# A change to a kernel

A Trainium2 kernel in raw Bass. Each change is traced through the code before it is run; then its result is given, and at the end why.

## The inputs

From the reference program:

~~~python
D_MODEL = 1024
BATCH = 1
SEQ = 256
DEPTH = 2
CHUNK = 64
Q_BLOCK = 128
PLE_DIM = 256
D_FF = 2816
CONV_DIM = 512
CONV_GROUPS = 8
CONV_K = 3
N_HEADS = 8
NOPE_DIM = 128
ROPE_DIM = 64
V_DIM = 128
Q_LORA = 384
KV_LORA = 256
ROPE_THETA = 10000.0
EPS = 1e-6
QK_DIM = NOPE_DIM + ROPE_DIM
ATTN_SCALE = QK_DIM ** -0.5
IN_SPLITS = (CONV_DIM, CONV_DIM, CONV_DIM, Q_LORA, KV_LORA, ROPE_DIM, D_MODEL, D_MODEL)
IN_COLS = sum(IN_SPLITS)
GLA_HEADS = 4
GLA_DK = D_MODEL // 2 // GLA_HEADS
GLA_DV = D_MODEL // GLA_HEADS
GLA_GATE_RANK = 16
GLA_TAU = 16.0
GLA_CHUNK = 64
NSA_HEADS = 16
NSA_GROUPS = 4
NSA_HPG = NSA_HEADS // NSA_GROUPS
NSA_HEAD_DIM = D_MODEL // NSA_HEADS
CMP_BLOCK = 32
CMP_STRIDE = 16
CMP_HIDDEN = 256
SLC_BLOCK = 64
SLC_TOP_N = 16
WINDOW = 512
ROPE_THETA_2 = 500000.0
ROT_DIM = NSA_HEAD_DIM // 4
N_EXPERTS = 16
N_EXPERT_GROUPS = 4
EXPERTS_PER_GROUP = N_EXPERTS // N_EXPERT_GROUPS
TOP_K = 2
D_FF_EXPERT = D_MODEL // 4
DN_ALPHA = (2 * DEPTH) ** 0.25
def setup_inputs(seed=0):
    out = dict(first_inputs(seed))
    for name, value in second_inputs(seed + 1).items():
        if name != "x":
            out[name + "_2"] = value
    return out
def setup_inputs(seed=0):
    import zlib
    import numpy as np
    out = dict(_drawn_inputs(seed))
    spreads = {}
    factors = {'nsa_cmp_pe_2': 2.721}
    for name, (base, spread) in spreads.items():
        noise = np.random.default_rng([zlib.crc32(name.encode()), seed]).standard_normal(out[name].shape)
        drawn = base * np.exp(spread * noise) if base else spread * noise
        out[name] = __import__('jax').numpy.asarray(drawn.astype(out[name].dtype))
    for name, factor in factors.items():
        out[name] = (out[name] * factor).astype(out[name].dtype)
    return out
~~~

## The kernel

This version passes the check below. Parts that the changes do not touch are left out, as marked.

~~~python
import math
from contextlib import ExitStack, contextmanager
import numpy as np
import concourse.bass as bass
from concourse import mybir
F32 = mybir.dt.float32
F32R = mybir.dt.float32r
BF16 = mybir.dt.bfloat16
I32 = mybir.dt.int32
ALU = mybir.AluOpType
ACT = mybir.ActivationFunctionType
AX = mybir.AxisListType
P = 128
T = 256
TT = T // P
D = 1024
KD = D // P
DEPTH = 2
# ... lines 19 to 24 left out
EPS, LN_EPS = 1e-6, 1e-5
GH, GDK, GDV, GRANK, GTAU = 4, 128, 256, 16, 16.0
# ... lines 27 to 32 left out
NE, EG = 16, 4
ALPHA = (2 * DEPTH) ** 0.25
# ... lines 35 to 39 left out
SIDE = 256
FF_TRIPS = DFF // SIDE
HB = DFF // P
PER_UNIT = UNIT // P
LAST_IN_UNIT = [[b for b in range(KD) if (HB * b + HB - 1) // PER_UNIT == u] for u in range(FF_TRIPS)]
SLOT = 32
SPARE = T // SLOT - 1
# ... lines 47 to 57 left out
PIECES = [(0, 2), (2, 4), (4, 6), (6, 8)]
# ... lines 59 to 114 left out
    seen = end[None, None, :] <= pos[:, :, None]
# ... lines 116 to 123 left out
    more = np.where(g[None, :, None] < g[:, None, None], SLOT * np.arange(1, SPARE + 1)[None, None], 4.0 * T)
# ... lines 125 to 145 left out
    units = []
# ... lines 147 to 153 left out
        half = ROPE // 2
# ... lines 155 to 198 left out
        for half in range(2):
# ... lines 200 to 241 left out
    def more(self, sem, n=1, tag=""):
        key = sem.name + tag
        self.count[key] = self.count.get(key, 0) + n
        return self.at(sem, tag)
    def at(self, sem, tag=""):
# ... lines 247 to 255 left out
        before = dict(self.count)
# ... lines 257 to 264 left out
def two_blocks(nc, per_trip, stream, expert_sets, consts, masks, smalls, x_in, p_in, pos_in, out):
    n_units = stream.shape[0]
    with ExitStack() as ctx:
        def sb(name, shape, dt=F32):
            return ctx.enter_context(nc.sbuf_tensor(name, shape, dt))
        def sem(name):
            return ctx.enter_context(nc.semaphore(name))
# ... lines 272 to 294 left out
        y_hi, y_lo = y_both[:, 0], y_both[:, 1]
# ... lines 296 to 301 left out
        psa = ctx.enter_context(nc.psum_tensor("psa", [P, 4, 512], F32))
        psd = ctx.enter_context(nc.psum_tensor("psd", [P, 4, 512], F32))
        def psa_of(bank):
            return psa[:, bank, :]
# ... lines 306 to 315 left out
        def const(name):
            o, n = CONST_AT[name]
            return cst[:, o:o + n]
        def small(name):
            o, n = SMALL_AT[name]
            return sml[:, o:o + n]
# ... lines 322 to 324 left out
        ident, ones = const("ident"), const("ones")
# ... lines 326 to 401 left out
        n_tok = x32[:].rearrange("p k t -> p (k t)").rearrange("p (a d) -> p a d", a=TT)
        parts_bn = stats[:, 0:48].rearrange("p (a j s) -> p a j s", a=TT, s=6)
        tok_mv = stats[:, 48:52].rearrange("p (a s) -> p a s", s=2)
        tok_rstd, tok_shift = stats[:, 52:54], stats[:, 54:56]
        rms_by_token = stats[:, 56:58]
        turn_psd = [psd_of(b) for b in range(4)]
# ... lines 408 to 440 left out
        unit_done = sem("unit_done")
# ... lines 442 to 457 left out
        x_ready = sem("x_ready")
# ... lines 459 to 486 left out
        moments_known = sem("moments_known")
        tok_rstd_ready = sem("tok_rstd_ready")
        shift_ready = sem("shift_ready")
        first_normal, second_normal = sem("first_normal"), sem("second_normal")
# ... lines 491 to 496 stand in the diff
        gates_ready, gates_out = sem("gates_ready"), sem("gates_out")
        mix_known = sem("mix_known")
        runs_known = sem("runs_known")
        act_copied, dve_copied = sem("act_copied"), sem("dve_copied")
# ... lines 501 to 506 left out
        quad_out, moe_hid_copied = sem("quad_out"), sem("moe_hid_copied")
        moe_out, moe_out_hi, moe_out_lo = sem("moe_out"), sem("moe_out_hi"), sem("moe_out_lo")
        stored = sem("stored")
        block = ctx.enter_context(nc.Block())
        def pair(bank):
            return psa[:, bank, :].rearrange("p (a t) -> p a t", a=2)
        def projected(tt, half):
            return psa[:, 2 * half:2 * half + 2, tt * T:tt * T + T]
        def scattered(tt, half):
            return scatter_banks[2 * half + tt].rearrange("p (a t) -> p a t", a=2)
        def normal(tt, half):
            return n_tok[:, tt, 512 * half:512 * half + 512].rearrange("p (a t) -> p a t", a=2)
        def hidden_banks(trip):
            return (psd, psa)[trip % 2]
        def output_bank(b):
            return (psa, psd)[b // 4][:, b % 4, :]
        def four(half, acc=psa):
            return acc[:, 2 * half:2 * half + 2, :].rearrange("p a (b t) -> p (a b) t", b=2)
        @block.sync
        def _(sp):
            seen = Seen("sp", per_trip)
            n = DEPTH * LAYER_COLS
            for dst, src in ((sml[:, 0:n], smalls[:, 0:n]), (h[:], x_in)):
                sp.dma_start(dst, src).then_inc(stream_in, 16)
            ring = [0]
            def fetch(at):
                s = ring[0] % SLOTS
                ring[0] += 1
                for c, landed in zip(UNIT_HALVES, (raw_full[s], raw_rest[s])):
                    sp.wait_ge(lo_done, seen.more(lo_done))
                    sp.dma_start(raw[:, s, c], stream[at, :, c]).then_inc(landed, 16)
            def experts(units_before, layer):
                for n in range(SETS):
                    place = n % PLACES
                    if n == 0:
                        sp.wait_ge(lo_done, 2 * (SLOTS + units_before))
                    elif n == 1:
                        sp.wait_ge(unit_done, SLOTS + units_before)
                    elif n >= PLACES:
                        sp.wait_ge(set_done, layer * SETS + n - PLACES + 1)
                    sp.dma_start(moe_w[:, EG * place:EG * place + EG, :].rearrange("p g c -> p (g c)"),
                                 expert_sets[layer * SETS + n]).then_inc(set_in[place], 16)
            dense = n_units - NSA_UNITS
            with seen.loop(sp, "units", dense // SLOTS) as i:
# ... lines 551 to 553 left out
                fetch(j)
            experts(dense, 0)
            sp.wait_ge(set_done, SETS - 2)
            ring[0] += 1
            for j in range(NSA_UNITS):
# ... lines 559 to 566 stand in the diff
        def _(pool):
            n = DEPTH * LAYER_COLS
            pool.wait_ge(stream_in, 32)
            pool.dma_start(cst[:], consts).then_inc(consts_in, 16)
            for dst, src in ((sml[:, n:], smalls[:, n:]), (masks32, masks), (pos1, pos_in), (p_all, p_in)):
# ... lines 572 to 610 left out
        def _(act):
# ... lines 612 to 614 left out
            def step(ins):
                ins.then_inc(act_step, 1)
                act.wait_ge(act_step, seen.more(act_step))
            def split_hi():
# ... lines 619 to 621 left out
                act.wait_ge(unit_done, seen.more(unit_done, tag="slot"))
# ... lines 623 to 649 left out
            def logs_and_powers():
                act.preload_act_table_set("natural_log_exp_and_others")
            def inverse_root(mean_square, features=D, eps=EPS):
# ... lines 653 to 655 left out
                act.activation(rstd[:], rstd[:], ACT.Exp, scale=-0.5).then_inc(rstd_ready, 1)
            def token_norm(i, z, banks, split=False):
                logs_and_powers()
                act.wait_ge(moments_known, seen.more(moments_known))
                step(act.activation(tok_rstd, tok_mv[:, :, 1], ACT.Ln, bias=LN_EPS / ALPHA ** 2))
                act.activation(tok_rstd, tok_rstd, ACT.Exp, scale=-0.5).then_inc(tok_rstd_ready, 1)
                act.wait_ge(shift_ready, seen.more(shift_ready))
                for tt in range(TT):
                    act.activation(normal(tt, 1), z(tt, 1), ACT.Identity, scale=tok_rstd[:, tt:tt + 1],
                                   bias=tok_shift[:, tt:tt + 1]).then_inc(second_normal, 1)
                if i % 2 == 0:
                    act.preload_act_table(ACT.Sigmoid)
                def scale_and_shift(pair_of):
                    act.wait_ge(turned, seen.more(turned, 2))
                    for k in (2 * pair_of, 2 * pair_of + 1):
                        c = i * KD + k
                        ins = act.activation(h[:, k, :], banks[pair_of][:, (k % 2) * T:(k % 2) * T + T], ACT.Identity,
                                             scale=small("ln_g")[:, c:c + 1], bias=small("ln_b")[:, c:c + 1])
                    ins.then_inc(odd_normed, 1)
                    shifted = seen.more(odd_normed)
                    if split:
                        act.wait_ge(odd_normed, shifted)
                def high(j):
                    lo, hi = PIECES[j]
                    act.activation(x_hi[:, lo:hi, :], h[:, lo:hi, :], ACT.Copy).then_inc(xh_ready, 1)
                if not split:
                    scale_and_shift(1)
                    scale_and_shift(3)
                    return
                for j in (0, 2):
                    act.wait_ge(even_normed, seen.more(even_normed))
# ... lines 687 to 692 stand in the diff
                        split_hi()
                    done = seen.more(unit_done, tag="result")
                    if after is not None:
                        act.wait_ge(unit_done, done)
                        after(j)
            def feed_forward(gains, to, ahead=False):
                split_hi()
                inverse_root(psa[:, 3, 0:T])
                act.preload_act_table(ACT.Silu)
                for i in range(FF_TRIPS):
                    acc = hidden_banks(i)
                    act.wait_ge(unit_done, seen.more(unit_done, tag="result"))
# ... lines 705 to 710 left out
                    act.wait_ge(unit_done, seen.more(unit_done, tag="result"))
# ... lines 712 to 724 left out
            def moe(last):
# ... lines 726 to 730 left out
                def silu(i):
# ... lines 732 to 738 left out
                    act.activation(moe_gate[:, q, :], run_banks[e % 2][q][:, 0:SIDE], ACT.Silu).then_inc(moe_silu, 1)
# ... lines 740 to 759 left out
                act.wait_ge(logits_out, seen.more(logits_out))
# ... lines 761 to 793 left out
            def attention(items, probs, probs_t):
                act.preload_act_table(ACT.Exp)
                for t in range(items + 4):
# ... lines 797 to 799 left out
                    if t < items:
                        act.wait_ge(nmax_ready, seen.more(nmax_ready))
                        b = 8 * (t % 4)
                        act.activation(probs[:, t % 3, 0:P], masked[:, t % 4, 0:P], ACT.Exp,
                                       bias=stats[:, b + 2:b + 3], scale=-1.0, accum_out=stats[:, b + 4:b + 5])
                        act.activation(probs[:, t % 3, P:384], masked[:, t % 4, P:384], ACT.Exp,
                                       bias=stats[:, b + 3:b + 4], scale=-1.0,
# ... lines 807 to 815 left out
            for l in range(DEPTH):
# ... lines 817 to 837 left out
                act.activation(g_conv, g_conv, ACT.Sigmoid).then_inc(act_out, 1)
# ... lines 839 to 841 left out
                act.activation(g_mla, g_mla, ACT.Sigmoid).then_inc(act_out, 1)
# ... lines 843 to 854 left out
                units(2, lambda j: act.activation(g_mla[:, 4 * j:4 * j + 4, :], four(j), ACT.Copy).then_inc(gate_out, 1),
                      ahead=1)
# ... lines 857 to 859 left out
                for j in range(4):
# ... lines 861 to 864 left out
                    act.activation(gj, gj, ACT.Sigmoid).then_inc(gate_out, 1)
# ... lines 866 to 880 left out
            act.activation(gla_t, gla_t, ACT.Ln, bias=1.0).then_inc(act_out, 1)
# ... lines 882 to 885 left out
            act.activation(gla_kend, gla_t, ACT.Exp, scale=1.0 / GTAU).then_inc(act_out, 1)
# ... lines 887 to 891 left out
            def head_deviations(half):
                act.wait_ge(stat_done, seen.more(stat_done))
                rs = gla_rs[:, 2 * half:2 * half + 2, :]
                step(act.activation(rs, psd[:, half, :].rearrange("p (b t) -> p b t", b=2), ACT.Ln,
                                    bias=LN_EPS, scale=1.0 / GDV))
                act.activation(rs, rs, ACT.Exp, bias=-math.log(ALPHA), scale=-0.5).then_inc(rstd_ready, 1)
            logs_and_powers()
# ... lines 899 to 901 left out
                if i == 2:
                    head_deviations(0)
            split_x(PIECES[0:2], x32, y_hi)
            head_deviations(1)
# ... lines 906 to 913 stand in the diff
            for a in range(2):
                units(1)
                act.wait_ge(x32_ready, seen.more(x32_ready))
                for i0 in (0, 8):
                    act.activation(by_block(y_hi, a)[:, i0:i0 + 8, 0:60].rearrange("p i (c g) -> p i c g", g=NG),
                                   block_tokens(a, i0), ACT.Copy)
                act.activation(by_block(y_hi, a)[:, :, 60:62], pe_both, ACT.Copy).then_inc(xh_ready, 1)
            units(2)
            act.wait_ge(pe_to_act, seen.more(pe_to_act))
            act.activation(nsa_gates, psd[:, 0, 0:96].rearrange("p (a c) -> p a c", a=2),
                           ACT.Sigmoid).then_inc(mix_known, 1)
# ... lines 925 to 930 left out
            act.activation(nsa_p, nsa_s, ACT.Exp).then_inc(act_out, 1)
# ... lines 932 to 934 left out
            def nsa_exp(t):
                act.wait_ge(nmax_ready, seen.more(nmax_ready))
                act.activation(nsa_probs[:, t % 4, 0:P], nsa_masked[:, t % 4, 0:P], ACT.Exp,
                               bias=nsa_top[:, t % 4, 0:1], scale=-1.0, accum_out=nsa_den[:, t % 4, 0:1])
                act.activation(nsa_probs[:, t % 4, P:384], nsa_masked[:, t % 4, P:384], ACT.Exp,
                               bias=nsa_top[:, t % 4, 1:2], scale=-1.0,
# ... lines 941 to 943 left out
            act.wait_ge(unit_done, seen.more(unit_done, tag="result"))
# ... lines 945 to 950 left out
            for t in range(0, items + 6, 2):
# ... lines 952 to 957 left out
                if t >= 8 and t % 4 == 0:
                    i = (t - 8) // 4
                    act.wait_ge(o_summed, seen.more(o_summed))
                    act.activation(y_hi[:, i, :], psd[:, 2 + i % 2, 0:T], ACT.Copy).then_inc(xh_ready, 1)
                if 0 <= t - 2 < items:
                    act.wait_ge(t_done, seen.more(t_done))
# ... lines 964 to 970 stand in the diff
        def _(dve):
            seen = Seen("dve", per_trip)
            seen.more(unit_done, SLOTS, "result")
            ring = [0]
            def step(ins):
                ins.then_inc(dve_step, 1)
                dve.wait_ge(dve_step, seen.more(dve_step))
            def mark(signal):
                dve.drain().then_inc(signal, 1)
            def settle():
                dve.drain()
            def split_lo():
                s = ring[0] % SLOTS
                ring[0] += 1
                for c in UNIT_HALVES:
                    dve.wait_ge(hi_done, seen.more(hi_done))
                    dve.tensor_tensor(w_lo[:, s, c], raw[:, s, c], w_hi[:, s, c], ALU.subtract).then_inc(lo_done, 1)
            def split_lo_half(half):
                s, c = ring[0] % SLOTS, UNIT_HALVES[half]
                dve.wait_ge(hi_done, seen.more(hi_done))
                dve.tensor_tensor(w_lo[:, s, c], raw[:, s, c], w_hi[:, s, c], ALU.subtract).then_inc(lo_done, 1)
                ring[0] += half
            def split_x(pieces, src, hi, lo, to=0):
                for a, b in pieces:
                    dve.wait_ge(xh_ready, seen.more(xh_ready))
                    dve.tensor_tensor(lo[:, to + a:to + b, :], src[:, a:b, :], hi[:, to + a:to + b, :],
                                      ALU.subtract).then_inc(x_ready, 1)
            def operand_lo(j, gains, to):
# ... lines 999 to 1003 left out
                ins.then_inc(x_ready, 1)
# ... lines 1005 to 1012 left out
            def moments_of(banks_of_piece, j):
                for tt, bank in banks_of_piece:
                    dve.bn_stats(parts_bn[:, tt, j, :], bank)
            def token_norm(i, z, banks, chunks, split=False):
                settle()
                for tt in range(TT):
                    ins = dve.bn_aggr(tok_mv[:, tt, :], parts_bn[:, tt, 0:chunks, :])
                ins.then_inc(moments_known, 1)
                dve.wait_ge(tok_rstd_ready, seen.more(tok_rstd_ready))
                dve.scalar_tensor_tensor(tok_shift, tok_mv[:, :, 0], -1.0, tok_rstd, ALU.mult,
                                         ALU.mult).then_inc(shift_ready, 1)
                for tt in range(TT):
                    dve.tensor_scalar(normal(tt, 0), z(tt, 0), tok_mv[:, tt, 0:1], tok_rstd[:, tt:tt + 1],
                                      ALU.subtract, ALU.mult).then_inc(first_normal, 1)
                g, b = small("ln_g"), small("ln_b")
                for pair_of in (0, 2):
                    dve.wait_ge(turned, seen.more(turned))
                    seen.more(turned)
                    for k in (2 * pair_of, 2 * pair_of + 1):
                        c = i * KD + k
                        ins = dve.tensor_scalar(h[:, k, :], banks[pair_of][:, (k % 2) * T:(k % 2) * T + T],
                                                g[:, c:c + 1], b[:, c:c + 1], ALU.mult, ALU.add)
                    ins.then_inc(even_normed, 1)
                if split:
                    settle()
                    split_x(PIECES, h, x_hi, x_lo)
            def units(n, after, early=False, ahead=None):
                for j in range(n):
                    late_split = early and j == n - 1
                    if not late_split and (ahead is None or j < ahead):
                        split_lo()
                    done = seen.more(unit_done, tag="result")
                    if after is not None:
                        settle()
                        dve.wait_ge(unit_done, done)
                        ins = after(j)
                        if ins is not None:
                            ins.then_inc(evac, 1)
                    if late_split:
                        split_lo()
# ... lines 1053 to 1058 left out
            def feed_forward(gains, to, ahead=False):
# ... lines 1060 to 1080 left out
                def output(b):
# ... lines 1082 to 1085 left out
                    bank, hb = output_bank(b), h[:, b, :]
# ... lines 1087 to 1090 left out
                piece = None
                for u in range(FF_TRIPS):
# ... lines 1093 to 1097 left out
                    if piece is not None:
# ... lines 1099 to 1101 left out
                        piece = None
                    for b in LAST_IN_UNIT[u]:
                        if b % 2 == 1:
                            piece = b // 2
# ... lines 1106 to 1144 left out
            for l in range(DEPTH):
# ... lines 1146 to 1150 left out
                first, second = slice(0, P // 2), slice(P // 2, P)
# ... lines 1152 to 1255 left out
                def residual(j):
                    hj = h[:, 2 * j:2 * j + 2, :]
                    dve.tensor_tensor(hj, hj, pair(j), ALU.add).then_inc(norm_in, 1)
                    if j > 0:
                        operand_lo(j - 1, gain("ffn2"), (y_hi, y_lo))
# ... lines 1261 to 1329 left out
            dve.tensor_tensor(gla_t.rearrange(by_chunk, c=CHUNK),
                              b_c[:, :, CHUNK - 1:CHUNK].broadcast_to([P, n_c, CHUNK]), b_c,
                              ALU.subtract).then_inc(for_act, 1)
# ... lines 1333 to 1383 left out
            def two_heads_normed(half):
                settle()
                wait_rstd()
                for i in (2 * half, 2 * half + 1):
                    for k in range(*PIECES[i]):
                        ins = dve.scalar_tensor_tensor(x32[:, k, :], x32[:, k, :], small("gla_g")[:, k % 2:k % 2 + 1],
# ... lines 1390 to 1393 left out
                dve.tensor_tensor(x32[:, 2 * i:2 * i + 2, :], pair(i), gla_r[:, 2 * i:2 * i + 2, :],
                                  ALU.mult).then_inc(heads_read, 1)
                if i == 2:
                    two_heads_normed(0)
# ... lines 1398 to 1408 stand in the diff
                    v = v.unsqueeze(3) if mine else v.unsqueeze(2)
                    return v.broadcast_to([P, n_x, EG, EG])
                full = slice(0, n_x * EG * EG)
                gt, ge = (t[:, full].rearrange("p (x j i) -> p x j i", j=EG, i=EG) for t in (r_gt, r_ge))
                dve.tensor_tensor(ge, at(score, False), at(score, True), ALU.is_ge)
                step(dve.tensor_tensor(gt, at(score, False), at(score, True), ALU.is_gt))
                lower = const("lower").bitcast(I32).unsqueeze(1).broadcast_to([P, n_x, EG * EG])
# ... lines 1416 to 1418 left out
            def moe(last):
                by_token = "p (a e) -> p a e"
                x_e = "p (x e) -> p x e"
                def tokens_lo(half):
                    c = slice(512 * half, 512 * half + 512)
# ... lines 1424 to 1428 left out
                def hidden(i):
# ... lines 1430 to 1433 left out
                    dve.scalar_tensor_tensor(moe_side[:, q, :], moe_gate[:, q, :], slot_gates[:, q, e:e + 1],
                                             run_banks[e % 2][q][:, SIDE:2 * SIDE], ALU.mult, ALU.mult).then_inc(moe_hid, 1)
# ... lines 1436 to 1443 left out
                def out_lo(half):
                    c = slice(512 * half, 512 * half + 512)
                    for q in range(QUADS):
                        dve.wait_ge(moe_out_hi, seen.more(moe_out_hi))
                        dve.tensor_tensor(y_l[:, q, c], run_banks[half][q], y_h[:, q, c].bitcast(F32),
                                          ALU.subtract).then_inc(moe_out_lo, 1)
                def moments(half):
                    for tt in range(TT):
                        dve.wait_ge(z_done, seen.more(z_done))
                        moments_of([(tt, scatter_banks[2 * half + tt])], half)
                dve.wait_ge(scores_ready, seen.more(scores_ready))
                bias = small("b_router").unsqueeze(1).broadcast_to([P, TT, NE])
# ... lines 1456 to 1463 left out
                step(dve.tensor_tensor(r_place, const("places").rearrange("p (n g) -> p n g", n=2).unsqueeze(2).broadcast_to(
                    [P, 2, TT, EG]), win.unsqueeze(1).broadcast_to([P, 2, TT, EG]), ALU.mult))
# ... lines 1466 to 1630 left out
            dve.tensor_tensor(rows_s, rows_s, top.unsqueeze(2).broadcast_to([P, nrow, 16]),
                              ALU.subtract).then_inc(for_act, 1)
# ... lines 1633 to 1653 left out
            def nsa_scale(t):
                i, branch, side_of = t // 4, t % 4 // 2, t % 2
# ... lines 1656 to 1660 left out
            for t in range(0, items + 6, 2):
# ... lines 1662 to 1664 left out
                if t == 0:
                    split_lo()
# ... lines 1667 to 1674 left out
                    nsa_scale(t)
                if t >= 8 and t % 4 == 0:
                    i = (t - 8) // 4
                    dve.wait_ge(xh_ready, seen.more(xh_ready))
# ... lines 1679 to 1686 stand in the diff
        def _(pe):
            seen = Seen("pe", per_trip)
            seen.more(lo_done, 2 * SLOTS)
            ring = [0]
            pending = []
            def take():
                s = ring[0] % SLOTS
                ring[0] += 1
                pe.wait_ge(lo_done, seen.more(lo_done, 2))
                return s
            def settle(leave=0):
                while len(pending) > leave:
                    signal = pending.pop(0)
                    pe.wait_ge(signal, seen.more(signal))
            def product(out, w, x, first, last, weights_move=False):
                (wh, wl), (xh, xl) = w, x
                for n, (a, b) in enumerate(((wh, xh), (wh, xl), (wl, xh))):
                    lhs, rhs = (b, a) if weights_move else (a, b)
                    ins = pe.matmul(out, lhs, rhs, start=first and n == 0, stop=last and n == 2,
                                    skip_group_check=True)
                return ins
            def parts(s, a, b):
                return w_hi[:, s, a:b], w_lo[:, s, a:b]
            def by_pieces(s, outs, x, ready):
                for piece in PIECES:
                    pe.wait_ge(ready, seen.more(ready))
# ... lines 1713 to 1717 left out
                ins.then_inc(unit_done, 1)
            def columns(outs, nk, x, k0=0, first_wait=(), ready=x_ready):
                s = take()
                n = len(outs)
                if first_wait == STARTS:
                    by_pieces(s, outs, x, ready)
                    return
                for j, out in enumerate(outs):
                    for k in range(nk):
                        if j == 0 and k in first_wait:
                            pe.wait_ge(ready, seen.more(ready))
# ... lines 1729 to 1731 left out
                ins.then_inc(unit_done, 1)
# ... lines 1733 to 1735 left out
            def dense(n, nk, blocks, operand, signal=evac, first_wait=(), k0=0, bank=0,
                      acc=psa, ready=x_ready):
                banks = max(1, blocks // 2)
                for j in range(n):
                    settle(4 // banks - 1)
                    b0 = 2 * ((bank + j * banks) % 4)
                    columns([block_of(b0 + i, acc) for i in range(blocks)], nk, operand, k0,
                            first_wait if j == 0 else (), ready)
                    if signal is not None:
                        pending.append(signal)
# ... lines 1746 to 1752 left out
            def keep_warm(n, bank):
                for _ in range(n):
                    pe.matmul(bank, zero[:, 0:P], zero[:], start=True, stop=True, skip_group_check=True)
            def residual(out, tt, ks, first=False):
                for n, k in enumerate(ks):
                    pe.matmul(out[:, n * P:n * P + P], h[:, k, tt * P:tt * P + P], ident,
                              start=first and n == 0, stop=False, is_transpose=True, skip_group_check=True)
# ... lines 1760 to 1778 stand in the diff
                    for tt in range(TT):
                        pe.wait_ge(ready, seen.more(ready))
                        for k in range(4 * half, 4 * half + 4):
                            c = (k % 2) * T + tt * P
                            ins = pe.transpose(banks[k // 2][:, c:c + P], n_tok[:, tt, k * P:k * P + P], ident)
                            if tt == 1 and k % 2 == 1:
                                ins.then_inc(turned, 1)
            def feed_forward(operand=x):
                def gate_up(acc, part, waits=()):
                    def high(j, ks):
                        for k in ks:
                            pe.matmul(acc[:, 2 * part + j, :], parts(s, (2 * k + j) * P, (2 * k + j + 1) * P)[0],
                                      operand[2][:, :, k, :], start=k == 0, stop=False, skip_group_check=True)
# ... lines 1792 to 1797 left out
                    for ks in [range(*piece) for piece in PIECES] if waits else [range(KD)]:
                        if waits:
                            pe.wait_ge(x_ready, seen.more(x_ready))
# ... lines 1801 to 1806 left out
                    ins.then_inc(unit_done, 1)
                scaled, made = seen.at(gate_scaled), seen.at(side_ready)
                for i in range(FF_TRIPS):
# ... lines 1810 to 1813 left out
                    if i == 0:
                        pe.wait_ge(consts_in, 16)
                        stat(psa[:, 3, 0:T], x32, 2, wait=folded)
# ... lines 1817 to 1820 left out
                for u in range(FF_TRIPS):
                    s = take()
                    first, after = PER_UNIT * u, PER_UNIT * u + PER_UNIT
                    for b in range(first // HB, (after - 1) // HB + 1):
                        out = output_bank(b)
                        here = range(max(first, b * HB), min(after, b * HB + HB))
                        for place in here:
# ... lines 1828 to 1833 left out
                            pe.matmul(out, parts(s, at * P, at * P + P)[0], hid_both[:, k], start=k == 0, stop=False,
                                      skip_group_check=True)
                        for place in here:
                            k, at = place - b * HB, place - first
                            ins = pe.matmul(out[:, 0:T], parts(s, at * P, at * P + P)[1], hid_both[:, k, 0, :],
                                            start=False, stop=k == HB - 1, skip_group_check=True)
                        if here[-1] == b * HB + HB - 1 and b < KD - 1:
                            ins.then_inc(bank_done, 1)
                    ins.then_inc(unit_done, 1)
                seen.more(gate_scaled, FF_TRIPS)
                seen.more(side_ready, FF_TRIPS)
# ... lines 1845 to 1859 stand in the diff
                            ins = pe.transpose(token_banks[2 * half + tt][:, k * P:k * P + P],
                                               h[:, 4 * half + k, tt * P:tt * P + P], ident)
                        ins.then_inc(token_out, 1)
                keep_warm(4, psa_of(2))
                pe.wait_ge(group_won, seen.more(group_won))
                n = TT * EG
                pe.matmul(psa[:, 1, 0:n], tri, r_win, start=True, stop=False, skip_group_check=True)
                pe.matmul(psa[:, 1, EG:n], ones, r_win[:, 0:EG], start=False, stop=False, skip_group_check=True)
                for tt in range(TT):
                    ins = pe.matmul(psa[:, 1, n:n + EG], ones, r_win[:, tt * EG:tt * EG + EG], start=False, stop=tt == 1,
                                    skip_group_check=True)
                ins.then_inc(ranked, 1)
                token = (token_h, token_l)
                keep_warm(6, psa_of(2))
                pe.wait_ge(slots_known, seen.more(slots_known))
                def gather(k, i):
                    for tt in range(TT):
                        ins = pe.matmul(gather_banks[k][:, 0:ROWS_OF_QUADS], token[i][:, tt, k * P:k * P + P],
                                        one_hot[:, tt, :], start=tt == 0 and i == 0, stop=tt == 1 and i == 1,
                                        skip_group_check=True)
# ... lines 1880 to 1991 left out
                for e in range(EG):
                    down(1, e)
                    if e == 0:
                        pe.wait_ge(moe_out_lo, seen.more(moe_out_lo, QUADS))
                        for piece in range(4):
                            residual(scatter_banks[piece], piece % 2, range(4 * (piece // 2), 4 * (piece // 2) + 4),
                                     first=True)
# ... lines 1999 to 2009 left out
            def attention(items, scores, lhs_v, probs, probs_t, meanwhile):
# ... lines 2011 to 2024 left out
                def weigh(t):
# ... lines 2026 to 2031 left out
                    pe.matmul(out[:, P:T], v1, probs_t[t % 2][:, T:384], start=False, stop=True,
                              skip_group_check=True).then_inc(pv_done, 1)
# ... lines 2034 to 2048 left out
            for l in range(DEPTH):
# ... lines 2050 to 2070 left out
                for tt in range(TT):
                    for half in range(2):
                        for k in range(2):
                            t0 = slice(tt * P, tt * P + P)
# ... lines 2075 to 2123 left out
            for k in range(KD):
                part = slice(LOW * (k % 4), LOW * (k % 4) + LOW)
                ins = pe.matmul(psd[part, 0, 0:T], w_low[:, k, :], h[:, k, :], start=k < 4, stop=k >= 4,
                                skip_group_check=True)
# ... lines 2128 to 2139 left out
            for m in range(4):
                s = take()
                for k in range(2):
                    kt = 2 * m + k
                    for tt in range(TT):
                        t0 = slice(tt * P, tt * P + P)
# ... lines 2146 to 2151 left out
                ins.then_inc(unit_done, 1)
# ... lines 2153 to 2158 left out
            for i in range(GH):
                for tt in range(TT):
                    t0 = slice(tt * P, tt * P + P)
# ... lines 2162 to 2190 left out
            for i in range(GH):
                for dv in range(2):
                    v0 = i * GDV + dv * P
                    for tt in range(TT):
                        pe.matmul(psa[:, i, dv * T + tt * P:dv * T + tt * P + P], gla_v[:, tt, v0:v0 + P],
                                  gla_scores[:, 2 * i + tt, :], start=dv == 0 and tt == 0, stop=False,
                                  skip_group_check=True)
                    for n in range(1, 4):
                        c = slice(n * CHUNK, (n + 1) * CHUNK)
                        ins = pe.matmul(psa[:, i, dv * T + n * CHUNK:dv * T + (n + 1) * CHUNK],
                                        gla_state[:, i, n - 1, dv * P:dv * P + P], gla_q[:, i, c],
                                        start=False, stop=dv == 1 and n == 3, skip_group_check=True)
                ins.then_inc(pe_to_act, 1)
                if i > 0:
                    head_square_sum(i - 1)
            head_square_sum(GH - 1)
            for bank in range(4):
# ... lines 2208 to 2214 stand in the diff
            w_gates = small("w_gates").rearrange("p (k c) -> p k c", k=KD)
            def mixing_gates(j):
                ready = (even_normed, odd_normed)[j % 2]
                pe.wait_ge(ready, seen.more(ready))
                for k in range(*PIECES[j]):
                    for tt in range(TT):
                        ins = pe.matmul(psd[:, 0, tt * 48:(tt + 1) * 48], h[:, k, tt * P:tt * P + P], w_gates[:, k, :],
                                        start=k == 0 and tt == 0, stop=k == KD - 1, skip_group_check=True)
                return ins
            def first_queries(s, j):
                pe.wait_ge(x_ready, seen.more(x_ready))
                for b in range(2):
                    for k in range(*PIECES[j]):
                        c = (2 * k + b) * P
                        ins = product(block_of(b), parts(s, c, c + P), (x[0][:, k, :], x[1][:, k, :]),
# ... lines 2230 to 2240 left out
            first_queries(s, 3).then_inc(unit_done, 1)
# ... lines 2242 to 2248 left out
            def compressed(kind, m, bank):
# ... lines 2250 to 2255 left out
                ins.then_inc(unit_done, 1)
            settle(2)
            pe.wait_ge(x_ready, seen.more(x_ready))
# ... lines 2259 to 2265 left out
            pe.wait_ge(x_ready, seen.more(x_ready))
# ... lines 2267 to 2314 left out
            for m in range(2):
# ... lines 2316 to 2319 left out
                for k in range(4):
                    kt = 4 * m + k
                    for tt in range(TT):
                        t0 = slice(tt * P, tt * P + P)
                        ins = product(psa[:, tt, :], parts(s, 512 * k, 512 * k + 512),
                                      (x_hi[:, kt, t0], x_lo[:, kt, t0]), kt == 0, kt == KD - 1, True)
                ins.then_inc(unit_done, 1)
# ... lines 2327 to 2360 left out
            for t in range(0, items + 6, 2):
# ... lines 2362 to 2374 left out
                    nsa_turn(t - 2)
                if 0 <= t - 4 < items and t % 4 == 0:
                    nsa_weigh_blocks((t - 4) // 4)
                if t == items + 2:
# ... lines 2379 to 2385 stand in the diff
    import concourse.bacc as bacc
    from concourse.bass_utils import run_bass_kernel_spmd
    a = {name: np.asarray(v) for name, v in inputs.items()}
    def by_feature(m):
# ... lines 2390 to 2404 left out
        out = nc.dram_tensor("result", (P, KD, T), F32, kind="ExternalOutput").ap()
# ... lines 2406 to 2413 left out
~~~

## The check

Each version is built for the chip and then run in the instruction-level simulator with its race detector on. The run must end, and the outputs must be finite and agree with the reference within bounds. A version can fail by a data race, a semaphore race, a deadlock, NaN or inf, wrong values, a read of memory that it has not written, or a refusal by the build. The simulator fills memory that was never written with NaN and refuses most reads of bytes that still belong to an earlier tile.

## Change 1, to the kernel above

~~~diff
--- before.py
+++ after.py
@@ -491,6 +491,7 @@
         turned = sem("turned")
         even_normed, odd_normed = sem("even_normed"), sem("odd_normed")
         token_out, token_hi = sem("token_out"), sem("token_hi")
+        tile_out = sem("tile_out")
         logits_out, tokens_known = sem("logits_out"), sem("tokens_known")
         scores_ready = sem("scores_ready")
         group_won, ranked, slots_known = sem("group_won"), sem("ranked"), sem("slots_known")
@@ -559,8 +560,8 @@
                 fetch(dense + j)
             experts(dense + NSA_UNITS, 1)
             for half in range(2):
-                sp.wait_ge(even_normed, 2 * 3 + half + 1)
-                sp.wait_ge(odd_normed, 2 * 3 + half + 1)
+                sp.wait_ge(even_normed, 2 * 4 + 2 + half + 1)
+                sp.wait_ge(odd_normed, 2 * 4 + 2 + half + 1)
                 sp.dma_start(out[:, 4 * half:4 * half + 4, :], h[:, 4 * half:4 * half + 4, :]).then_inc(stored, 16)
             sp.wait_ge(stored, 2 * 16)
         @block.gpsimd
@@ -687,6 +688,27 @@
                     high(j)
                     scale_and_shift(j + 1)
                     high(j + 1)
+            def tile_norm(i, tt, z, banks):
+                act.wait_ge(moments_known, seen.more(moments_known))
+                rs = tok_rstd[:, tt:tt + 1]
+                step(act.activation(rs, tok_mv[:, tt, 1:2], ACT.Ln, bias=LN_EPS / ALPHA ** 2))
+                act.activation(rs, rs, ACT.Exp, scale=-0.5).then_inc(tok_rstd_ready, 1)
+                act.wait_ge(shift_ready, seen.more(shift_ready))
+                act.activation(normal(tt, 1), z(tt, 1), ACT.Identity, scale=rs,
+                               bias=tok_shift[:, tt:tt + 1]).then_inc(second_normal, 1)
+                for pair_of in (1, 3):
+                    act.wait_ge(turned, seen.more(turned, 2))
+                    for k in (2 * pair_of, 2 * pair_of + 1):
+                        c, t0 = i * KD + k, (k % 2) * T + tt * P
+                        ins = act.activation(h[:, k, tt * P:tt * P + P], banks[pair_of][:, t0:t0 + P], ACT.Identity,
+                                             scale=small("ln_g")[:, c:c + 1], bias=small("ln_b")[:, c:c + 1])
+                    ins.then_inc(odd_normed, 1)
+                seen.more(odd_normed, 2)
+            def projection_norm(i):
+                logs_and_powers()
+                for tt in range(TT):
+                    tile_norm(i, tt, projected, turn_psd)
+                act.preload_act_table(ACT.Sigmoid)
             def units(n, after=None, ahead=0):
                 for j in range(n):
                     if j >= ahead:
@@ -906,8 +928,8 @@
             split_x(PIECES[2:4], x32, y_hi)
             units(2)
             seen.more(unit_done, 2, "result")
-            token_norm(0, projected, turn_psd)
-            seen.more(even_normed, 2)
+            projection_norm(0)
+            seen.more(even_normed, 4)
             moe(last=False)
             token_norm(1, scattered, turn_rest, split=True)
             units(2)
@@ -964,7 +986,7 @@
                     act.activation(nsa_probs_t[:, (t - 2) % 4], psd[:, 0, 0:384], ACT.Copy).then_inc(pt_ready, 1)
             units(2)
             seen.more(unit_done, 2, "result")
-            token_norm(2, projected, turn_psd)
+            projection_norm(2)
             moe(last=True)
             token_norm(3, scattered, turn_rest)
         @block.vector
@@ -1398,11 +1420,42 @@
             split_x(PIECES[0:2], x32, y_hi, y_lo)
             two_heads_normed(1)
             split_x(PIECES[2:4], x32, y_hi, y_lo)
-            def projected_moments(j):
-                moments_of([(tt, psa[:, j, tt * T:tt * T + T]) for tt in range(TT)], j)
+            def tile_norm(i, tt, z, banks):
+                settle()
+                rs = tok_rstd[:, tt:tt + 1]
+                dve.bn_aggr(tok_mv[:, tt, :], parts_bn[:, tt, 0:4, :]).then_inc(moments_known, 1)
+                dve.wait_ge(tok_rstd_ready, seen.more(tok_rstd_ready))
+                dve.scalar_tensor_tensor(tok_shift[:, tt:tt + 1], tok_mv[:, tt, 0:1], -1.0, rs, ALU.mult,
+                                         ALU.mult).then_inc(shift_ready, 1)
+                dve.tensor_scalar(normal(tt, 0), z(tt, 0), tok_mv[:, tt, 0:1], rs,
+                                  ALU.subtract, ALU.mult).then_inc(first_normal, 1)
+                g, b = small("ln_g"), small("ln_b")
+                for pair_of in (0, 2):
+                    dve.wait_ge(turned, seen.more(turned))
+                    seen.more(turned)
+                    for k in (2 * pair_of, 2 * pair_of + 1):
+                        c, t0 = i * KD + k, (k % 2) * T + tt * P
+                        ins = dve.tensor_scalar(h[:, k, tt * P:tt * P + P], banks[pair_of][:, t0:t0 + P],
+                                                g[:, c:c + 1], b[:, c:c + 1], ALU.mult, ALU.add)
+                    ins.then_inc(even_normed, 1)
+            def projection_norm(i):
+                def moments(j, tt):
+                    moments_of([(tt, psa[:, j, tt * T:tt * T + T])], j)
+                split_lo()
+                dve.wait_ge(unit_done, seen.more(unit_done, tag="result"))
+                for tt in range(TT):
+                    moments(0, tt)
+                split_lo()
+                for j in range(1, 4):
+                    dve.wait_ge(tile_out, seen.more(tile_out))
+                    moments(j, 0)
+                tile_norm(i, 0, projected, turn_psd)
+                for j in range(1, 4):
+                    dve.wait_ge(unit_done, seen.more(unit_done, tag="result"))
+                    moments(j, 1)
+                tile_norm(i, 1, projected, turn_psd)
             mark(arena_free)
-            units(4, projected_moments, ahead=2)
-            token_norm(0, projected, turn_psd, 4)
+            projection_norm(0)
             def beats(score, n_x, rank):
                 def at(t, mine):
                     v = t[:, 0:n_x * EG].rearrange("p (x e) -> p x e", e=EG)
@@ -1679,8 +1732,7 @@
                     dve.tensor_tensor(y_lo[:, i, :], psd[:, 2 + i % 2, 0:T], y_hi[:, i, :],
                                       ALU.subtract).then_inc(o_done, 1)
             split_lo()
-            units(4, projected_moments, ahead=2)
-            token_norm(2, projected, turn_psd, 4)
+            projection_norm(2)
             moe(last=True)
             token_norm(3, scattered, turn_rest, 2)
         @block.tensor
@@ -1760,19 +1812,50 @@
             def projected_residual(bank):
                 for tt in range(TT):
                     residual(psa[:, bank, tt * T:tt * T + T], tt, (2 * bank, 2 * bank + 1), first=tt == 0)
+            def projected_tile(s, j, tt, first_wait=(), ready=x_ready):
+                t0 = slice(tt * P, tt * P + P)
+                for k in range(KD):
+                    if k in first_wait:
+                        pe.wait_ge(ready, seen.more(ready))
+                    ins = product(psa[:, j, tt * T:tt * T + T], parts(s, k * SIDE, k * SIDE + SIDE),
+                                  (y_hi[:, k, t0], y_lo[:, k, t0]), False, k == KD - 1, True)
+                return ins
+            def turn_tile(tt, banks):
+                for half, ready in enumerate((first_normal, second_normal)):
+                    pe.wait_ge(ready, seen.more(ready))
+                    for k in range(4 * half, 4 * half + 4):
+                        c = (k % 2) * T + tt * P
+                        ins = pe.transpose(banks[k // 2][:, c:c + P], n_tok[:, tt, k * P:k * P + P], ident)
+                        if k % 2 == 1:
+                            ins.then_inc(turned, 1)
+            def logits(tt):
+                w = small("w_router").rearrange("p (k e) -> p k e", k=KD)
+                for j, piece in enumerate(PIECES):
+                    ready = (even_normed, odd_normed)[j % 2]
+                    pe.wait_ge(ready, seen.more(ready))
+                    for k in range(*piece):
+                        ins = pe.matmul(psd[:, 0, tt * NE:tt * NE + NE], h[:, k, tt * P:tt * P + P], w[:, k, :],
+                                        start=k == 0, stop=k == KD - 1, skip_group_check=True)
+                return ins
             def out_projection(first_wait=(), ready=x_ready, late_residual=False):
-                for j in range(4):
-                    s = take()
+                s = take()
+                projected_tile(s, 0, 0, first_wait, ready)
+                projected_tile(s, 0, 1).then_inc(unit_done, 1)
+                places = []
+                for j in range(1, 4):
+                    places.append(take())
                     if j == 3 and late_residual:
                         projected_residual(3)
-                    for tt in range(TT):
-                        t0 = slice(tt * P, tt * P + P)
-                        for k in range(KD):
-                            if j == 0 and tt == 0 and k in first_wait:
-                                pe.wait_ge(ready, seen.more(ready))
-                            ins = product(psa[:, j, tt * T:tt * T + T], parts(s, k * SIDE, k * SIDE + SIDE),
-                                          (y_hi[:, k, t0], y_lo[:, k, t0]), False, k == KD - 1, True)
-                    ins.then_inc(unit_done, 1)
+                    projected_tile(places[-1], j, 0).then_inc(tile_out, 1)
+                for j in range(1, 4):
+                    projected_tile(places[j - 1], j, 1).then_inc(unit_done, 1)
+                    if j == 1:
+                        turn_tile(0, turn_psd)
+                    elif j == 2:
+                        logits(0)
+                keep_warm(10, turn_psd[3])
+                turn_tile(1, turn_psd)
+                logits(1).then_inc(logits_out, 1)
             def token_norm(banks):
                 keep_warm(12, banks[3])
                 for half, ready in enumerate((first_normal, second_normal)):
@@ -1845,15 +1928,7 @@
                 seen.more(hid_ready, FF_TRIPS)
                 seen.more(norm_in, 4)
             def moe():
-                tri, w = const("earlier"), small("w_router").rearrange("p (k e) -> p k e", k=KD)
-                for j, piece in enumerate(PIECES):
-                    ready = (even_normed, odd_normed)[j % 2]
-                    pe.wait_ge(ready, seen.more(ready))
-                    for k in range(*piece):
-                        for tt in range(TT):
-                            ins = pe.matmul(psd[:, 0, tt * NE:tt * NE + NE], h[:, k, tt * P:tt * P + P], w[:, k, :],
-                                            start=k == 0 and tt == 0, stop=k == KD - 1, skip_group_check=True)
-                ins.then_inc(logits_out, 1)
+                tri = const("earlier")
                 for half in range(2):
                     for tt in range(TT):
                         for k in range(4):
@@ -2208,7 +2283,6 @@
                 pe.wait_ge(heads_read, bank + 1)
                 projected_residual(bank)
             out_projection(STARTS)
-            token_norm(turn_psd)
             moe()
             ring[0] += 1
             token_norm(turn_rest)
@@ -2379,7 +2453,6 @@
                     for bank in range(3):
                         projected_residual(bank)
             out_projection((KD - 2, KD - 1), o_done, late_residual=True)
-            token_norm(turn_psd)
             moe()
             token_norm(turn_rest)
 def kernel(**inputs):
~~~

### Trace

1. The hunks in order.
 - Semaphores: `tile_out` is added.
 - SP: the last waits on `even_normed`/`odd_normed` become 11 and 12.
 - ACT: `tile_norm` and `projection_norm` are added. They use `tok_mv`, `tok_rstd`, `tok_shift`, `n_tok`, psa banks 2-3 and psd banks 1, 3.
 - ACT calls: norms 0 and 2 go through `projection_norm`, with `seen.more(even_normed, 4)` after norm 0.
 - DVE: `tile_norm` and `projection_norm` replace `units(4, projected_moments, ahead=2)` plus `token_norm`, twice.
 - PE: `projected_tile`, `turn_tile` and `logits` are added, and `out_projection` is reordered. The logits leave `moe()`, and two `token_norm(turn_psd)` calls go.

2. Norm counts. Each projection norm now gives two `even_normed` and two `odd_normed` per tile, so 4 of each. Norms 0 to 3 give 4, 2, 4, 2. Before norm 3 the total is 10. SP waits 11 for blocks 0-3 (even pair 0, odd pair 1) and 12 for blocks 4-7. `2 * 4 + 2 + half + 1` is 11 and 12, which matches.

3. PE's counts. `logits(0)` and `logits(1)` take two even and two odd each, so 4. `mixing_gates` then starts at 5. On ACT, `seen.more(odd_normed, 2)` per tile gives 4, and `seen.more(even_normed, 4)` puts the split waits of norm 1 at 5 and 6. These agree.

4. `turned`. `turn_tile` increments after k = 1, 3, 5, 7, so banks 0, 1, 2, 3 give 1, 2, 3, 4. DVE waits 1, counts one more, waits 3, counts 4. ACT waits 2 and 4. For tile 1 the values are 5, 7 and 6, 8. Each wait names the bank that is read next.

5. The statistics handshake. Per tile DVE increments `moments_known` once, ACT answers with `tok_rstd_ready` once, DVE with `shift_ready` once. ACT reads `rs` as a scale only after `shift_ready`, which follows completion of its own Exp. DVE reads `tok_mv` as a scalar only after `tok_rstd_ready`, which follows `bn_aggr`. `settle()` drains the `bn_stats` writes before `bn_aggr`. No stale same-engine read is found.

6. Can the slots deadlock? PE takes units 1, 2, 3 before it finishes unit 1. DVE's second `split_lo()` comes after the wait for unit 0, which PE completes fully first. With three slots, unit 3 needs only unit 0's slot. The value of `SLOTS` is on a left-out line, so this closes only for three or more; two would block. The two-unit lead (`ahead=2`) suggests at least three, but the printed lines do not settle it.

7. Do the logits survive in psd bank 0? `logits(0)` writes columns 0:16 after the first even wait, when DVE has read bank 0 of tile 0. `turn_tile(1)` writes columns 128:256 and 384:512. `logits(1)` writes 16:32 with `start=k == 0`. Per the Trainium skill's PSUM page a start clears written bits over the bank and leaves data alone, and tile 0's sum is already complete. ACT reads after `logits_out`. The values stand.

8. `keep_warm(10, turn_psd[3])` overwrites bank 3 of psd. It follows `logits(0)`, whose second odd wait comes after ACT's read of that bank. Safe.

9. `n_tok` aliases `x32`. Tile 0's normals are written while PE still runs `projected_tile`, but those operands are `y_hi`, `y_lo` and the weights. `projected_residual(3)` reads `h` before `projected_tile(3, 0)`, and `h` is written only after `turned`. No overlap is seen.

10. psa bank ownership, in PE order: (0,0), (0,1) `unit_done`; (1,0), (2,0), (3,0) with `tile_out` 1, 2, 3; then (1,1) `unit_done`; `turn_tile(0)`; (2,1); `logits(0)`; (3,1). Pair (j,1) is bank j, columns 256:512.

11. Is (2,1) guarded? `turn_tile(0)` waits `first_normal` and `second_normal`. These come after DVE's moments and both engines' reads of tile 0 in banks 0-3. So (2,1) and (3,1) write banks 2 and 3 only after those reads. Closed by `pe.wait_ge(ready, seen.more(ready))`.

12. Is (1,1) guarded? Between `projected_tile(3, 0).then_inc(tile_out, 1)` and `projected_tile(1, 1)` there is no wait. The last PE wait before is `take()` for unit 3, on `lo_done`. DVE raises that in its second `split_lo()`, ahead of `dve.wait_ge(tile_out, ...)` and `moments(1, 0)`. Nothing orders (1,1) after any DVE read of bank 1.

13. Which reads are exposed? `moments(1, 0)` reads psa bank 1, columns 0:256, after `tile_out` 1. In `tile_norm(i, 0, ...)`, `dve.tensor_scalar(normal(0, 0), z(0, 0), ...)` reads `psa[:, 0:2, 0:T]`, which is banks 0 and 1. It starts after moments of bank 3, `bn_aggr` and an ACT round trip of Ln and Exp. PE meanwhile issues 24 matmuls of 256 columns into bank 1; near 107 ns each when warm that is about 2.6 µs, starting when `tile_out` reaches 3. The read can fall inside that window.

14. Do disjoint columns help? No byte is shared. But the Trainium skill's PSUM page says a TensorE write and a VectorE read in one bank and quadrant at once collide even at disjoint columns, and that nothing arbitrates. All 128 partitions are used on both sides, so every quadrant is shared.

15. Did the old order have this? There `unit_done` for bank j came after both tiles, and PE moved to bank j+1. After bank 3, PE's next waits were on both normals. The hazard is new, from splitting bank 1 into two visits.

16. The other same-bank pairs: moments (0,0) and (0,1) come after unit 0 while PE is in bank 1 or later; moments(j, 1) follow `unit_done`, with PE past bank j; ACT reads banks 2-3 before (2,1). The second projection, in the NSA layer, repeats step 12.

17. Weighing. Counts, handshakes, the logits columns and the writes of banks 2 and 3 hold. The one uncovered pair is PE's write of psa bank 1 for tile 1 against DVE's reads of tile 0 in that bank, first met in the first projection. The expected failure is a PSUM bank conflict. The remaining doubts are whether the detector judges by bank or by byte, and the unseen `SLOTS`.

Verdict before the run: it fails with a data race (chance of passing: 33 in 100).

### Result

The version failed with a data race.

~~~text
PsumBankConflict: PSUM bank conflict (core 0): PE WRITE(psa) and the earlier DVE READ(psa) both use PSUM bank 1, partitions 0-31, and nothing orders them: the earlier instruction is DVE instruction #1338 and engine PE is only synchronized with DVE instructions through #1337.
Prior Instruction I-5878 : DVE BNStats wait:S[tile_out]>=1 out=[dt.float32@stats_set+6:[[64, 128], [1, 6]]] in=[dt.float32@psa_set+512:[[2048, 128], [1, 256]]] 
Current Instruction I-16164 :  PE Matmult out=[dt.float32@psa_set+768:[[2048, 128], [1, 256]]] in=[dt.float32r@w_hi_set+2048:[[6144, 128], [1, 256]], dt.float32r@y_both_50_set+128:[[4096, 128], [1, 128]]] start_tensor_calc=False stop_tensor_calc=False tile_size=(128, 128) tile_position=(0, 0) 
~~~

## Trying a fix

Step 12 found it: the write at `psa_set+768` is `projected_tile(places[0], 1, 1)`, and the read at `psa_set+512` is `moments(1, 0)`, waiting on `tile_out>=1`. A repair must also cover the normal's read in step 13, so `turn_tile(0, turn_psd)` moves ahead.

~~~diff
--- before.py
+++ after.py
@@ -1848,9 +1848,8 @@
                         projected_residual(3)
                     projected_tile(places[-1], j, 0).then_inc(tile_out, 1)
+                turn_tile(0, turn_psd)
                 for j in range(1, 4):
                     projected_tile(places[j - 1], j, 1).then_inc(unit_done, 1)
-                    if j == 1:
-                        turn_tile(0, turn_psd)
-                    elif j == 2:
+                    if j == 2:
                         logits(0)
                 keep_warm(10, turn_psd[3])
~~~

Both normal waits now precede every second visit to banks 1 to 3, in both projections, since they follow all tile 0 reads. DVE and ACT need only the three `tile_out` increments for those normals, so no cycle appears and no count changes. The 6144-element row of `w_hi` fits three slots of 2048, which answers step 6. The remaining risk is a later conflict in psd or a numerical fault that the first stop hid. Chance of passing: 88 in 100.

The patched version passed the check.

The pass confirms that both normal waits of `turn_tile(0, turn_psd)` suffice in the simulator; the patched version was not run on a chip. The forecast's "need only the three `tile_out` increments" is false: the normals also need unit 0's `unit_done`, which PE has already raised. The patch cures the fault but adds more order than needed: bank 1's second visit now also waits for `second_normal`, whose ACT read is of banks 2 and 3. Holding bank 1's second visit until the DVE normal has read that bank gives up the product's overlap with tile 0's statistics and the DVE normal; the wait for ACT's normal is the extra part.

## Why change 1 failed

The Trainium skill's PSUM page gives the rule: two engines on one bank and quadrant at once collide even at disjoint columns, and nothing arbitrates. Before the change, the product loop filled each bank in one visit, and `unit_done` let DVE in only afterwards, so inside that loop no return to a bank needed a wait.

A chip is exposed too (not run). The named read likely ends earlier, since two more tile products separate it from the write. The later `tensor_scalar` on banks 0 and 1 is as unguarded and likely overlaps the write.

The trace in hindsight. Step 12 decided it, and steps 14 and 15 hold. Step 13 followed the `tensor_scalar` read; the message names the earlier `moments(1, 0)`, which steps 12 and 13 had included. Recounted: 8 × 3 = 24 matmuls of 256 columns, about 2.6 µs at the warm rate measured for bf16; the operands here are float32r. Step 6 rested on the left-out `SLOTS`; the patched version ended its run with the same `take()` order, so that block did not occur. Step 17's doubt is settled: for two different engines in PSUM, as here, the detector judges by bank, not by byte.

To carry over. When a loop that filled each PSUM bank in one visit is split so that TensorE returns to a bank, check that the return is ordered after every other engine's read or write of that bank in the same quadrants, even in other columns.
